# A change to a kernel

A Trainium2 kernel in raw Bass. Each change is traced through the code before it is run; then its result is given, and at the end why.

## The inputs

From the reference program:

~~~python
D_MODEL = 1024
BATCH = 1
SEQ = 256
DEPTH = 2
HEAD_DIM = 64
ROPE_THETA = 10000.0
EPS = 1e-6
Q_BLOCK = 128
A_HEADS = 4
MOBA_BLOCK = 256
MOBA_TOPK = 3
B_HEADS = 8
B_KV_HEADS = 2
WINDOW = 128
C_HEADS = 4
C_HALF = HEAD_DIM // 2
N_BRANCH = 3
D_FF = 2816
CONV_W = 3
A_W = A_HEADS * HEAD_DIM
B_QW = B_HEADS * HEAD_DIM
B_KVW = B_KV_HEADS * HEAD_DIM
C_W = C_HEADS * HEAD_DIM
IN_SIZES = (A_W, A_W, A_W, B_QW, B_KVW, B_KVW, C_W, C_W, C_W, N_BRANCH * D_MODEL)
IN_COLS = sum(IN_SIZES)
SPLIT_POINTS = tuple(np.cumsum(IN_SIZES)[:-1].tolist())
DEPTH_2 = 4
N_MIXERS = 3
RET_HEADS = 4
RET_DK = D_MODEL // RET_HEADS
RET_DV = 2 * RET_DK
RET_CHUNK = 128
GN_EPS = 1e-5
LRU_WIDTH = (5 * D_MODEL) // 4
LRU_BLOCKS = 10
LRU_BLOCK_DIM = LRU_WIDTH // LRU_BLOCKS
CONV_WIDTH = 4
LRU_C = 8.0
MLA_HEADS = 8
MLA_NOPE = 128
MLA_ROPE = 64
MLA_V = 128
MLA_Q_RANK = 384
MLA_KV_RANK = 256
ATTN_BLOCK = 128
D_FF_2 = 4 * D_MODEL
ROPE_BASE = 10000.0
LN_EPS = 1e-5
RMS_EPS = 1e-6
def setup_inputs(seed=0):
    out = dict(first_inputs(seed))
    for name, value in second_inputs(seed + 1).items():
        if name != "x":
            out[name + "_2"] = value
    return out
def setup_inputs(seed=0):
    import zlib
    import numpy as np
    out = dict(_drawn_inputs(seed))
    spreads = {}
    factors = {'qn_a': 8.0,
     'kn_a': 8.0,
     'qn_b': 8.0,
     'kn_b': 8.0,
     'sinks': 7.847,
     'qn_c': 4.759,
     'kn_c': 4.295,
     'subln': 4.365,
     'mlp_norm': 3.463,
     'conv_b': 5.791,
     'ret_gn_g_2': 8.0,
     'lru_conv_b_2': 8.0,
     'lru_b_a_2': 8.0,
     'lru_b_x_2': 8.0,
     'mla_q_norm_2': 8.0,
     'mla_kv_norm_2': 8.0,
     'mla_w_uq_2': 3.663}
    for name, (base, spread) in spreads.items():
        noise = np.random.default_rng([zlib.crc32(name.encode()), seed]).standard_normal(out[name].shape)
        drawn = base * np.exp(spread * noise) if base else spread * noise
        out[name] = __import__('jax').numpy.asarray(drawn.astype(out[name].dtype))
    for name, factor in factors.items():
        out[name] = (out[name] * factor).astype(out[name].dtype)
    return out
~~~

## The kernel

This version passes the check below. Parts that the changes do not touch are left out, as marked.

~~~python
from contextlib import ExitStack, contextmanager
import numpy as np
import concourse.bass as bass
from concourse import mybir
ALU = mybir.AluOpType
ACT = mybir.ActivationFunctionType
F32 = mybir.dt.float32
F32R = mybir.dt.float32r
I32 = mybir.dt.int32
AX = mybir.AxisListType.X
P = 128
S = 256
TT = S // P
# ... lines 14 to 20 stand in the diff
ALPHA = (2.0 * 4) ** 0.25
A_H, B_H, B_KV, C_H = 4, 8, 2, 4
# ... lines 23 to 37 left out
C_ID = 0
# ... lines 39 to 44 left out
C_INV = C_SS32 + TT * 32
C_LAM = C_INV + 2
C_ALL = C_LAM + DEPTH
PF_ATTN, PF_MLP, PF_CB, PF_CW = 0, 8, 16, 60
PF = 192
G_RET, G_LCW, G_LCB, G_BA, G_BX, G_LAM, G_QN, G_KN = 0, 32, 72, 82, 92, 102, 112, 115
G_ALL = 117
NORMS = 8
LN_G, LN_B = 0, NORMS * DT
T_QA, T_KA, T_QB, T_KB, T_QC, T_KC, T_SUB = 0, 64, 128, 192, 256, 288, 320
T_SINK, T_L = 384, 392
T_ALL = 520
def shape_constants():
# ... lines 58 to 65 left out
    for dim, cc, ss in ((HD, C_CC64, C_SS64), (32, C_CC32, C_SS32)):
        inv = (1.0 / (np.float32(10000.0) ** (np.arange(0, dim, 2, dtype=np.float32) / np.float32(dim)))).astype(np.float32)
        ang = np.arange(S, dtype=np.float32)[:, None] * inv[None, :]
# ... lines 69 to 76 left out
    c[:, C_INV + 1] = np.tile(inv, 4)
# ... lines 78 to 93 left out
    def at(self, turns, more=0):
# ... lines 95 to 128 left out
def plan():
    slots, banks, tabs, his = Ring(NSLOT), Ring(NBANK), Ring(1), Ring(1)
# ... lines 131 to 136 left out
    def bank(name, ns, hi=False):
        for n in ns:
            banks.take(name, n)
            if hi:
                his.take(name, n)
# ... lines 142 to 148 stand in the diff
            slot("w_in", [c])
# ... lines 150 to 204 left out
    def layer_norm(n):
        tabs.take("ln", n, weight=32)
        if n < 7:
            bank("ln", [(n, k) for k in range(4)], True)
# ... lines 209 to 222 left out
    def retention(n):
# ... lines 224 to 229 left out
        for h in range(4):
            bank(k + "o", [2 * h, 2 * h + 1])
            for c in (16 + 2 * h, 17 + 2 * h):
                slot(k + "w", [c])
# ... lines 234 to 239 stand in the diff
    mlp(0)
# ... lines 241 to 288 left out
def build(nc, I, out):
    slots, banks, tabs, his = plan()
    with ExitStack() as ctx:
        def sb(name, *shape, dt=F32):
            return ctx.enter_context(nc.sbuf_tensor(name, [P, *shape], dt))
# ... lines 294 to 299 left out
        x = sb("x", TT, D)
        xn = sb("xn", TT, D)
        spl = [sb(f"split{i}", 2 * DT * S, dt=F32R) for i in range(2)]
        con = sb("con", C_ALL)
        par = sb("par", DEPTH, PF)
# ... lines 305 to 315 stand in the diff
        acc = ctx.enter_context(nc.psum_tensor("acc", [P, TT, D], F32))
        def area(at, *shape):
            n = int(np.prod(shape))
            a = arena[:, at:at + n]
            if len(shape) == 2:
                return a.rearrange("p (a b) -> p a b", b=shape[1])
            if len(shape) == 3:
                return a.rearrange("p (a b c) -> p a b c", b=shape[1], c=shape[2])
            return a
        ident = con[:, C_ID:C_ID + P]
        causal = con[:, C_CAUSAL:C_CAUSAL + MAP]
# ... lines 327 to 337 stand in the diff
        v1 = area(3328, TT, QKV - ROPED)
# ... lines 339 to 391 left out
        slot_lo = [sem(f"slot_lo{r}") for r in range(NSLOT)]
# ... lines 393 to 399 stand in the diff
                 "ry_ready lru_nl lru_exp lru_ratio lru_root lru_gated lru_product lru_y kpe_copied mcT_ready ckv_squared ckv_var ckv_std cn_ready rope_w "
                 "mla_max mla_probs tab_full tab_free hi_out product_ready ln_var ln_std ln_scaled ln_gained turned_gained trig_ready stored").split()
        V = {n: sem(n) for n in names}
        block = ctx.enter_context(nc.Block())
        def full(eng, u, turns):
            eng.wait_ge(bank_full[u.r], u.uses.at(turns, 1))
# ... lines 406 to 415 left out
            def ahead(self, u, turns, last=None):
                self.upto(u.seq + AHEAD, turns, last)
# ... lines 418 to 424 left out
        def evacuated(eng, u, turns):
            eng.wait_ge(bank_read[u.r], u.uses.at(turns, 2))
        @block.sync
        def _(sp):
            def load(u, turns, *moves):
                sp.wait_ge(slot_lo[u.r], u.uses.at(turns, 1))
                for dst, src in moves:
                    sp.dma_start(dst, src).then_inc(slot_full[u.r], 16)
# ... lines 433 to 444 left out
            sp.dma_start(con[:, :], I["consts"]).then_inc(V["loaded"], 16)
            with sp.Fori(0, DEPTH) as L:
                t = {"L": L}
                def of(name):
# ... lines 449 to 454 stand in the diff
                put(slots["w_p", 3], t, rows(of("w_pc"), 0))
# ... lines 456 to 463 left out
                with sp.Fori(0, 4) as it:
                    for s in (1, 2):
                        step(s, {"L": L, "it": it}, it * 512)
                for s in (9, 10):
# ... lines 468 to 473 stand in the diff
                for k, w in enumerate(("ln_g_2", "ln_b_2")):
                    sp.dma_start(tab[:, k * D:(k + 1) * D],
                                 I[w][n // 2, n % 2, :].rearrange("(o d) -> o d", o=1).to_broadcast([P, D]))\
                        .then_inc(V["tab_full"], 16)
            def mlp(n):
                w1, w2 = I["mlp_w1_2"][n], I["mlp_w2_2"][n]
# ... lines 480 to 490 left out
            def retention(n):
# ... lines 492 to 495 left out
                sp.wait_ge(V["tab_free"], u.uses.at(t, 1))
                sp.dma_start(tab[:, 0:RH * MAP], I["decay"]).then_inc(V["tab_full"], 16)
# ... lines 498 to 538 left out
        def _(pe):
# ... lines 540 to 557 left out
            def wait(sem, value):
                flush()
                pe.wait_ge(sem, value)
# ... lines 561 to 566 left out
            def open_bank(u, turns):
                pe.wait_ge(bank_read[u.r], u.uses.at(turns, 1))
                return bank[u.r], bank_full[u.r]
# ... lines 570 to 638 left out
            def norm_transposes(us, turns, sem, count):
                opened = [None] * len(us)
                for tt in range(TT):
                    wait(sem, count + tt + 1)
# ... lines 643 to 658 left out
            pe.wait_ge(V["loaded"], 16)
            pe.wait_ge(V["rows_loaded"], ROWS_DMAS * 16)
            pe.wait_ge(V["zeroed"], 1)
            o, end = open_bank(banks["par", 0], {})
            for i in range(DEPTH):
# ... lines 664 to 673 stand in the diff
                    ab = pairs(m)
# ... lines 675 to 688 left out
            with pe.Fori(0, DEPTH) as L:
# ... lines 690 to 709 left out
                def probs(g, js, first):
# ... lines 711 to 714 left out
                    for j in range(len(js)):
                        src = sc1[:, g % 2, j if g < 3 else 2 * j, :]
# ... lines 717 to 759 left out
                for b, (ks, cs) in enumerate((((0, 1), (0,)), ((2, 3, 4, 5), (1, 2)), ((6, 7), (3,)))):
                    if b == 2:
                        wait(V["yc_ready"], L + 1)
# ... lines 763 to 778 left out
                def up(s, turns):
                    for gv in range(2):
                        two_tiles(slots["up", (s, gv)], banks["up", (s, gv)], turns,
# ... lines 782 to 787 stand in the diff
            in_sbuf("x0", t)
            def layer_norm(n):
                norm_transposes(normed(n), t, V["ln_scaled"], 2 * n)
# ... lines 791 to 796 left out
            def retention(n):
# ... lines 798 to 802 left out
                wait(V["rot_out"], (8, 19)[n])
# ... lines 804 to 926 left out
        def col(a, n=1):
            return stat[:, a:a + n]
# ... lines 929 to 938 left out
        LAM, LAM_E, NLAM, SUBG = 312, 314, 316, 320
        SP, SPA, SPE, SPZ, SPZ2, SPQ = 384, 394, 404, 414, 424, 434
        BN, MV, LVAR, LSTD, LR = 444, 480, 488, 490, 492
        C_SSQ, C_VAR, C_STD, C_R = 496, 500, 504, 508
        PROD, JUNK = 512, 576
# ... lines 944 to 981 left out
        def _(act):
            A = nc.scalar.activation
            def copy(o, i, u, func=ACT.Copy, **kw):
                return A(o, i, func, **kw).then_inc(bank_read[u.r], 1)
            def split(u, turns):
                act.wait_ge(slot_full[u.r], u.fills.at(turns, u.weight))
                act.wait_ge(slot_free[u.r], u.uses.at(turns, 1))
                A(whi[u.r][:, 0:u.cols], raw[u.r][:, 0:u.cols], ACT.Copy).then_inc(slot_hi[u.r], 1)
            weights = Splitter(split)
            act.dma_start(posi[:, :], I["positions_2"].to_broadcast([P, S])).then_inc(V["pos_loaded"], 16)
            act.dma_start(x[:, :, :], I["x"][0].rearrange("(t p) d -> p t d", p=P)).then_inc(V["x_loaded"], 16)
            for i in range(DEPTH):
                taps = I["conv_w"][i].rearrange("j (f p) -> (j f) p", p=P)
                for dst, src in ((prows[0:8, i, 0, :], I["attn_norm"][i].rearrange("(f p) -> f p", p=P)),
                                 (prows[8:16, i, 0, :], I["mlp_norm"][i].rearrange("(f p) -> f p", p=P)),
                                 (prows[16:60, i, 0, :], I["conv_b"][i].rearrange("(f p) -> f p", p=P)),
# ... lines 998 to 1027 stand in the diff
                    act.wait_ge(V["x_ready"], count + tt + 1)
                    A(xn[:, tt, :], x[:, tt, :], ACT.Square, accum_out=col(N_SSQ + tt)).then_inc(V["x_squared"], 1)
                    act.wait_ge(V["var_ready"], count + tt + 1)
                    A(col(N_STD + tt), col(N_VAR + tt), ACT.Sqrt).then_inc(V["std_ready"], 1)
# ... lines 1032 to 1040 left out
            def exps(maxed, probs, g, turns, count, scale, sc, sink=False):
# ... lines 1042 to 1044 left out
                for tt in range(TT):
                    c0, c1 = tt * P, (2 * tt + 1) * P
                    for j in range(4):
                        s = sc[:, g % 2, j, c0:c1]
                        i = A(s, s, ACT.Exp, bias=sm(g, 1, tt, j), scale=scale, accum_out=sm(g, 2, tt, j))
                i.then_inc(V[probs], 1)
            def hi_part(name, k, o, turns):
                u = banks[name, k]
                full(act, u, turns)
                k = k if isinstance(k, int) else k[1]
                A(o[0][:, 2 * k:2 * k + 2, :], bank[u.r][:, :].rearrange("p (a s) -> p a s", s=S), ACT.Copy)\
                    .then_inc(V["hi_out"], 1)
# ... lines 1057 to 1064 stand in the diff
                    A(o, qk[:, :, c:c + n], ACT.Square).then_inc(V["qk_squared"], 1)
                for c in range(9):
# ... lines 1067 to 1073 left out
                        squares(tmab[0][:, :, 0:512], QA1, 512, (0, 1))
                    if c == 6:
# ... lines 1076 to 1081 stand in the diff
                    weights.ahead(slots["w_in", 9 + n], t)
                    u = banks["g", n]
                    full(act, u, t)
# ... lines 1085 to 1159 left out
            def layer_norm(n, last=False):
                roots_next()
                for tt in range(TT):
                    act.wait_ge(V["ln_var"], 2 * n + tt + 1)
                    A(col(LSTD + tt), col(LVAR + tt), ACT.Sqrt).then_inc(V["ln_std"], 1)
                if not last:
                    for k in range(4):
                        act.wait_ge(V["turned_gained"], 4 * n + k + 1)
                        A(hT[0][:, 2 * k:2 * k + 2, :], gained[:, k, :, :], ACT.Copy).then_inc(V["hi_out"], 1)
            def mlp(n):
                w1, w2 = f"w1_{n}", f"w2_{n}"
# ... lines 1171 to 1191 left out
            def retention(n):
# ... lines 1193 to 1195 left out
                for c in range(8, 16):
                    weights.ahead(slots[k + "w", c], t)
                    if n == 0 and c == 8:
                        act.wait_ge(V["softplus_in"], 1)
                        A(col(SPE, LT), col(SPA, LT), ACT.Exp, scale=-1.0).then_inc(V["softplus_exp"], 1)
                    copies(k + "w", c, rv[:, :, (c - 8) * 256:(c - 7) * 256])
                for h in range(RH):
                    weights.ahead(slots[k + "w", 16 + 2 * h], t)
                    act.wait_ge(V["gn_var"], 4 * n + h + 1)
                    A(col(LSTD, 2), col(LVAR, 2), ACT.Sqrt).then_inc(V["gn_std"], 1)
# ... lines 1206 to 1209 left out
                for i in range(8):
# ... lines 1211 to 1216 stand in the diff
            layer_norm(0)
# ... lines 1218 to 1236 left out
            for g in range(2):
# ... lines 1238 to 1241 left out
                act.drain()
                A(lr[:, fs, :], la[:, fs, :], ACT.Square).then_inc(V["lru_exp"], 1)
# ... lines 1244 to 1304 left out
        def _(dve):
            T, TS, TTO = nc.vector.tensor_copy, nc.vector.tensor_scalar, nc.vector.tensor_tensor
            STT, RED = nc.vector.scalar_tensor_tensor, nc.vector.tensor_reduce
            def d():
                dve.drain()
# ... lines 1310 to 1314 left out
            def lo_part(name, k, o, turns):
                u = banks[name, k]
                dve.wait_ge(V["hi_out"], his[name, k].uses.at(turns, 1))
                k = k if isinstance(k, int) else k[1]
# ... lines 1319 to 1348 stand in the diff
            full(dve, u, {})
            for i in range(DEPTH):
                o = bank[u.r][:, i * PF:(i + 1) * PF]
                T(par[:, i, 0:60], o[:, 0:60])
# ... lines 1353 to 1365 stand in the diff
                nc.vector.reciprocal(col(r, n), col(std, n))
# ... lines 1367 to 1370 left out
            def rms_norm(name, turns, count, gain, first, added=None):
                for tt in range(TT):
# ... lines 1373 to 1375 left out
                    TS(col(N_VAR + tt), col(N_SSQ + tt), 1.0 / D, EPS, ALU.mult, ALU.add).then_inc(V["var_ready"], 1)
# ... lines 1377 to 1381 left out
                    TS(xn[:, tt, :], x[:, tt, :], col(N_R + tt), None, ALU.mult).then_inc(V["xn_ready"], 1)
                weights.upto(first, turns)
                for k in range(4):
# ... lines 1385 to 1391 left out
                    i.then_inc(bank_read[u.r], 1)
            def masked_max(name, ms, turns, sc, g, mask, scale, maxed, sink=None):
                for j, m in enumerate(ms):
                    u = banks[name, m]
                    full(dve, u, turns)
                    TTO(sc[:, g % 2, j, :], bank[u.r][:, 0:MAP], mask, ALU.add).then_inc(bank_read[u.r], 1)
# ... lines 1398 to 1401 left out
                if sink is None:
                    TS(sm(g, 1), sm(g, 0), -scale, None, ALU.mult).then_inc(V[maxed], 1)
                else:
# ... lines 1405 to 1409 left out
                    TS(sm(g, 1), sm(g, 0), -1.0, None, ALU.mult)
# ... lines 1411 to 1413 left out
            def lo_hidden(h, turns, r):
# ... lines 1415 to 1439 stand in the diff
                        u = banks["qkv", c]
                        full(dve, u, t)
                        for c0, n, o, at in chunk_parts(c):
# ... lines 1443 to 1448 stand in the diff
                ks = col(K_SSQ, 68).rearrange("p (t h) -> p t h", t=TT)
# ... lines 1450 to 1456 left out
                TS(kv[:, :, 18:34], ks[:, :, 18:34], 1.0 / 32, EPS, ALU.mult, ALU.add).then_inc(V["qk_var"], 1)
# ... lines 1458 to 1482 left out
                def values(g, js):
# ... lines 1484 to 1489 left out
                    if g >= 3:
# ... lines 1491 to 1496 left out
                        for tt in range(TT):
                            c0, c1 = tt * P, (2 * tt + 1) * P
# ... lines 1499 to 1551 left out
                def lo_merged(f):
                    dve.wait_ge(V["hi_out"], his["merged", f].uses.at(t, 1))
                    TTO(mrgs[1][:, 2 * f:2 * f + 2, :], mrg[:, f, :].rearrange("p (a s) -> p a s", s=S),
                        f32(mrgs[0][:, 2 * f:2 * f + 2, :]), ALU.subtract).then_inc(V["merged"], 1)
                for b in range(3):
# ... lines 1557 to 1560 left out
                    for f in range(4):
# ... lines 1562 to 1565 left out
                        TTO((mt1 if b else mrg)[:, f, :], bank[u.r][:, :],
                            gat[:, 8 * b + 2 * f:8 * b + 2 * f + 2, :].rearrange("p a s -> p (a s)"),
                            ALU.mult).then_inc(bank_read[u.r], 1)
                        if b == 2:
                            d()
                            TTO(mrg[:, f, :], mrg[:, f, :], mt1[:, f, :], ALU.add).then_inc(V["merge_added"], 1)
                            if f:
                                lo_merged(f - 1)
                lo_merged(3)
                weights.ahead(slots["w_p", 3], t)
                for c in range(4):
                    weights.ahead(slots["w_out", c], t)
                rms_norm("n2", t, L * 4 + 2, PF_MLP, slots["up", (0, 0)].seq, L * 4)
                last = slots["down", 11].seq
                def step(s, turns, n):
                    for gv in range(2):
# ... lines 1582 to 1593 left out
                        i.then_inc(bank_read[u.r], 1)
# ... lines 1595 to 1607 left out
            def copies(name, k, dst):
                u = banks[name, k]
                full(dve, u, t)
                T(dst, bank[u.r][:, :].rearrange("p (a s) -> p a s", s=dst.shape[-1])).then_inc(bank_read[u.r], 1)
            def turn_x(name, keys):
                for k in keys:
                    lo_part(name, k, hT, t)
            def layer_norm(n, last=False):
                def variance(tt):
                    dve.wait_ge(V["acc_full"], 8 + 2 * n + tt + 1)
                    STT(out=xn[:, tt, :], in0=x[:, tt, :], scalar=ALPHA, in1=acc[:, tt, :], op0=ALU.mult, op1=ALU.add)
                    d()
                    for h in range(2):
                        nc.vector.bn_stats(col(BN + 12 * tt + 6 * h, 6), xn[:, tt, h * 512:(h + 1) * 512])
                    d()
                    nc.vector.bn_aggr(col(MV + 2 * tt, 2), col(BN + 12 * tt, 12))
                    d()
                    TS(col(LVAR + tt), col(MV + 2 * tt + 1), LN_EPS, None, ALU.add).then_inc(V["ln_var"], 1)
                def scaled(tt):
                    dve.wait_ge(V["ln_std"], 2 * n + tt + 1)
                    nc.vector.reciprocal(col(LR + tt), col(LSTD + tt))
                    d()
                    TS(xn[:, tt, :], xn[:, tt, :], col(MV + 2 * tt), col(LR + tt), ALU.subtract, ALU.mult)\
                        .then_inc(V["ln_scaled"], 1)
                variance(0)
                variance(1)
                scaled(0)
                scaled(1)
                if not last:
                    def lo(k):
                        dve.wait_ge(V["hi_out"], his["ln", (n, k)].uses.at(t, 1))
                        TTO(hT[1][:, 2 * k:2 * k + 2, :], gained[:, k, :, :], f32(hT[0][:, 2 * k:2 * k + 2, :]),
                            ALU.subtract).then_inc(bank_read[banks["ln", (n, k)].r], 1)
                    for k in range(4):
                        u = banks["ln", (n, k)]
                        full(dve, u, t)
                        for j in range(2):
                            f = n * DT + 2 * k + j
                            i = TS(gained[:, k, j, :], bank[u.r][:, j * S:(j + 1) * S],
                                   parl[:, LN_G + f:LN_G + f + 1], parl[:, LN_B + f:LN_B + f + 1], ALU.mult, ALU.add)
                        i.then_inc(V["turned_gained"], 1)
                        if k:
                            lo(k - 1)
                    lo(3)
                else:
                    d()
                dve.wait_ge(V["tab_full"], tabs["ln", n].fills.at(t, 32))
                TTO(x[:, 0, :], xn[:, 0, :], tab[:, 0:D], ALU.mult)
                d()
                TTO(x[:, 0, :], x[:, 0, :], tab[:, D:2 * D], ALU.add)
                dve.wait_ge(V["ln_gained"], n + 1)
                dve.drain().then_inc(V["x_ready"], 1)
                dve.drain().then_inc(V["tab_free"], 1)
            def mlp(n):
                w1, w2 = f"w1_{n}", f"w2_{n}"
                def step(s, turns):
# ... lines 1664 to 1667 left out
                    if s:
                        weights.ahead(slots[w2, s], turns)
                    lo_hidden(his[f"hid{n}", s], turns, s % 3)
                step(0, t)
                with dve.Fori(0, 4) as it, weights.loop(slots[w1, 1].seq, 6):
                    for s in (1, 2, 3):
                        step(s, {"it": it})
                for s in (13, 14, 15):
                    step(s, t)
                weights.ahead(slots[w2, 16], t)
            def project(name, n):
                for c in range(n):
                    weights.ahead(slots[name, c], t)
            def softplus():
                TS(col(SPZ, LT), parg[:, G_LAM:G_LAM + LT], -1.0, None, ALU.mult)
                d()
                TTO(col(SPA, LT), parg[:, G_LAM:G_LAM + LT], col(SPZ, LT), ALU.max).then_inc(V["softplus_in"], 1)
                dve.wait_ge(V["softplus_exp"], 1)
                TS(col(SPZ2, LT), col(SPE, LT), 2.0, None, ALU.add)
# ... lines 1687 to 1717 left out
            def retention(n):
# ... lines 1719 to 1733 left out
                for h in range(RH):
# ... lines 1735 to 1748 left out
                    for tt, u in enumerate(us):
                        TS(ro[:, tt, h * RDV:(h + 1) * RDV], bank[u.r][:, :], col(MV + 2 * tt), col(LR + tt),
                           ALU.subtract, ALU.mult).then_inc(bank_read[u.r], 1)
                    weights.ahead(slots[k + "w", 17 + 2 * h], t)
                weights.ahead(slots[k + "wo", 0], t)
                def lo(i):
                    dve.wait_ge(V["hi_out"], his[k + "t", i].uses.at(t, 1))
                    TTO(ryT[1][:, 2 * i:2 * i + 2, :], rg[:, 2 * i:2 * i + 2, :], f32(ryT[0][:, 2 * i:2 * i + 2, :]),
                        ALU.subtract).then_inc(V["ry_ready"], 1)
                for c in range(16, 24):
                    evacuated(dve, banks[k + "w", c], t)
                for i in range(8):
                    u = banks[k + "t", i]
                    full(dve, u, t)
                    for j in range(2):
                        f = 2 * i + j
                        last = STT(out=rg[:, f, :], in0=bank[u.r][:, j * S:(j + 1) * S],
                                   scalar=parg[:, G_RET + 16 * n + f:G_RET + 16 * n + f + 1], in1=rg[:, f, :],
                                   op0=ALU.mult, op1=ALU.mult)
                    last.then_inc(bank_read[u.r], 1)
                    if i:
# ... lines 1770 to 1775 stand in the diff
            layer_norm(0)
            mlp(0)
            layer_norm(1)
            for c in range(5):
                weights.ahead(slots["lw", c], t)
                u = banks["lw", c]
                dve.wait_ge(V["conv_scaled"], 44 + c + 1)
                for sh in (1, 2, 3):
                    for j in range(2):
                        f = 2 * c + j
                        tap = G_LCW + 10 * (3 - sh) + f
# ... lines 1787 to 1790 left out
                last.then_inc(bank_read[u.r], 1)
# ... lines 1792 to 1821 left out
            for g in range(2):
                fs = slice(5 * g, 5 * g + 5)
                dve.wait_ge(V["hi_out"], his["lru", g].uses.at(t, 1))
                TTO(lyT[1][:, fs, :], lr[:, fs, :], f32(lyT[0][:, fs, :]), ALU.subtract).then_inc(V["lru_y"], 1)
            project("lwo", 5)
            layer_norm(2)
            mlp(1)
            layer_norm(3)
            for c in range(2):
                weights.ahead(slots["mw", c], t)
            dve.wait_ge(V["ckv_squared"], 1)
            TS(col(C_VAR, 2), col(C_SSQ, 2), 1.0 / QR, EPS, ALU.mult, ALU.add)
            TS(col(C_VAR + 2, 2), col(C_SSQ + 2, 2), 1.0 / KVR, EPS, ALU.mult, ALU.add).then_inc(V["ckv_var"], 1)
# ... lines 1835 to 1843 left out
            for i in range(3):
# ... lines 1845 to 1850 left out
                last.then_inc(bank_read[u.r], 1)
            for f in range(3):
                n = 2 if f < 2 else 1
                dve.wait_ge(V["hi_out"], his["mc", f].uses.at(t, 1))
                TTO(mcT[1][:, 2 * f:2 * f + n, :], mcg[:, 2 * f:2 * f + n, :], f32(mcT[0][:, 2 * f:2 * f + n, :]),
                    ALU.subtract).then_inc(V["mcT_ready"], 1)
            for i in range(4):
                weights.ahead(slots["muq", i], t)
            def values_out(i):
# ... lines 1860 to 1862 left out
                T(mv[:, tt, g * 512:(g + 1) * 512], bank[u.r][:, :]).then_inc(bank_read[u.r], 1)
# ... lines 1864 to 1873 left out
            for g in range(2):
# ... lines 1875 to 1877 left out
                for tt in range(TT):
                    u = banks["my", 2 * g + tt]
                    full(dve, u, t)
                    TTO(y2[:, tt, g * 512:(g + 1) * 512].rearrange("p (h n) -> p h n", n=P),
                        bank[u.r][:, :].rearrange("p (h n) -> p h n", n=P), spread(sm(g, 4, tt), 4, P), ALU.mult)\
                        .then_inc(bank_read[u.r], 1)
            for i in range(4):
                lo_part("mt", i, yT2, t)
            project("mwo", 4)
            layer_norm(4)
            mlp(2)
            layer_norm(5)
            retention(1)
            layer_norm(6)
            mlp(3)
# ... lines 1893 to 1899 stand in the diff
                normed_rope(TTO, lambda: pool.drain(), QC1, 18, 16, 32, ((T_QC, 8), (T_KC, 8)), C_CC32, C_SS32, tmc)
# ... lines 1901 to 1916 left out
            def layer_norm(n):
                pool.wait_ge(V["ln_scaled"], 2 * n + 2)
                pool.wait_ge(V["tab_full"], tabs["ln", n].fills.at({}, 32))
                TTO(x[:, 1, :], xn[:, 1, :], tab[:, 0:D], ALU.mult)
                pool.drain()
                TTO(x[:, 1, :], x[:, 1, :], tab[:, D:2 * D], ALU.add).then_inc(V["ln_gained"], 1)
# ... lines 1923 to 1984 left out
~~~

## The check

Each version is built for the chip and then run in the instruction-level simulator with its race detector on. The run must end, and the outputs must be finite and agree with the reference within bounds. A version can fail by a data race, a semaphore race, a deadlock, NaN or inf, wrong values, a read of memory that it has not written, or a refusal by the build. The simulator fills memory that was never written with NaN and refuses most reads of bytes that still belong to an earlier tile.

## Change 1, to the kernel above

~~~diff
--- before.py
+++ after.py
@@ -14,7 +14,7 @@
 D = 1024
 DT = D // P
 DEPTH = 2
-ROWS_DMAS = 5 * DEPTH + 10
+ROWS_DMAS = 5 * DEPTH
 HD = 64
 EPS = 1e-6
 LN_EPS = 1e-5
@@ -142,7 +142,7 @@
     def slot(name, ns, cols=SLOT):
         for n in ns:
             slots.take(name, n, weight=16).cols = cols
-    bank("par", range(3))
+    bank("par", [0])
     with both("L", DEPTH):
         bank("n1", range(4), True)
         for c in range(9):
@@ -234,6 +234,7 @@
                 bank(k + "w", [c])
         bank(k + "t", range(8), True)
         slot(k + "wo", range(8))
+    bank("par", [1, 2])
     bank("x0", range(4), True)
     retention(0)
     layer_norm(0)
@@ -305,11 +306,12 @@
         parc = sb("parc", PF)
         parg = sb("parg", G_ALL)
         parl = sb("parl", P)
-        tok = sb("tok", DEPTH, T_ALL)
         tokc = sb("tokc", T_ALL)
         trig = sb("trig", 4, S)
         stat = sb("stat", 1024)
         posi = sb("posi", S, dt=I32)
+        posf, ang, whole = (sb(name, S) for name in ("posf", "ang", "whole"))
+        grow, lnrow = sb("grow", P), sb("lnrow", P)
         arena = sb("arena", 17408)
         zeros = sb("zeros", 512, dt=mybir.dt.bfloat16)
         bank = [ctx.enter_context(nc.psum_tensor(f"bank{r}", [P, 512], F32)) for r in range(NBANK)]
@@ -327,11 +329,6 @@
         band = con[:, C_BAND:C_BAND + MAP]
         cosr, sinr, cos4, sin4 = (trig[:, i, :] for i in range(4))
         prows = area(0, DEPTH, 2, P)
-        grow = area(512, P)
-        lnrow = area(640, P)
-        ang = area(1024, 4, S)
-        turn = area(2048, 4, S)
-        posf = area(3072, S)
         qk = area(0, TT, ROPED)
         sc1 = area(0, 2, 4, MAP)
         mt1 = area(0, 4, 512)
@@ -393,7 +390,7 @@
         slot_free = [sem(f"slot_free{r}") for r in range(NSLOT)]
         bank_full = [sem(f"bank_full{r}") for r in range(NBANK)]
         bank_read = [sem(f"bank_read{r}") for r in range(NBANK)]
-        names = ("loaded pos_loaded x_loaded rows_loaded tok_loaded zeroed angles_ready softplus_in softplus_exp lam_in lam_exp "
+        names = ("loaded pos_loaded x_loaded rows_loaded grows_loaded tok_loaded zeroed angles_ready softplus_in softplus_exp lam_in lam_exp "
                  "x_squared var_ready std_ready xn_ready qk_squared qk_var qk_std qk_scaled roped_ab roped_c "
                  "scores_max probs diff_ready yc_var yc_std yc_ready branches_added merge_added merged acc_full x_ready "
                  "conv_scaled silu_done hid_ready hid_used relu_done rot_out gn_var gn_std "
@@ -449,6 +446,13 @@
                     return I[name][bass.ds(L, 1)].rearrange("o a b -> (o a) b")
                 for c in range(21):
                     put(slots["w_in", c], t, columns(of("w_in"), c * 256))
+                    if c == 5:
+                        for at, n, name in ((T_QA, 64, "qn_a"), (T_KA, 64, "kn_a"), (T_QB, 64, "qn_b"), (T_KB, 64, "kn_b"),
+                                            (T_QC, 32, "qn_c"), (T_KC, 32, "kn_c"), (T_SUB, 64, "subln"), (T_SINK, 8, "sinks"),
+                                            (T_L, 32, "lam_q1"), (T_L + 32, 32, "lam_q2"), (T_L + 64, 32, "lam_k1"),
+                                            (T_L + 96, 32, "lam_k2")):
+                            sp.dma_start(tokc[:, at:at + n], I[name][bass.ds(L, 1)]
+                                          .to_broadcast([P, n])).then_inc(V["tok_loaded"], 16)
                 put(slots["w_p", 0], t, rows(of("w_pa"), 0))
                 put(slots["w_p", 1], t, rows(of("w_pb"), 0))
                 put(slots["w_p", 2], t, rows(of("w_pb"), 256))
@@ -468,6 +472,18 @@
                     step(s, t)
                 put(slots["down", 11], t, rows(of("w_down"), 10 * 256))
             t = {}
+            for at, n, src in ((G_RET, 32, I["ret_gn_g_2"].rearrange("n (f p) -> (n f) p", p=P)),
+                               (G_LCW, 40, I["lru_conv_w_2"][0].rearrange("j (f p) -> (j f) p", p=P)),
+                               (G_LCB, 10, I["lru_conv_b_2"].rearrange("n (f p) -> (n f) p", p=P)),
+                               (G_BA, 10, I["lru_b_a_2"].rearrange("n (f p) -> (n f) p", p=P)),
+                               (G_BX, 10, I["lru_b_x_2"].rearrange("n (f p) -> (n f) p", p=P)),
+                               (G_LAM, 10, I["lru_lam_2"].rearrange("n (f p) -> (n f) p", p=P)),
+                               (G_QN, 3, I["mla_q_norm_2"].rearrange("n (f p) -> (n f) p", p=P)),
+                               (G_KN, 2, I["mla_kv_norm_2"].rearrange("n (f p) -> (n f) p", p=P))):
+                sp.dma_start(grow[at:at + n, :], src).then_inc(V["grows_loaded"], 16)
+            for at, name in ((LN_G, "ln_g_2"), (LN_B, "ln_b_2")):
+                sp.dma_start(lnrow[at:at + NORMS * DT, :], I[name].rearrange("n i (f p) -> (n i f) p", p=P))\
+                    .then_inc(V["grows_loaded"], 16)
             def layer_norm(n):
                 u = tabs["ln", n]
                 sp.wait_ge(V["tab_free"], u.uses.at(t, 1))
@@ -664,10 +680,6 @@
                 nc.tensor.transpose(o[:, i * PF:i * PF + 64], prows[0:64, i, 0, :], ident[0:64, 0:64])
                 mm_t = nc.tensor.transpose(o[:, i * PF + 64:(i + 1) * PF], prows[:, i, 1, :], ident)
             mm_t.then_inc(end, 1)
-            o, end = open_bank(banks["par", 1], {})
-            nc.tensor.transpose(o[:, 0:G_ALL], grow[0:G_ALL, :], ident[0:G_ALL, 0:G_ALL]).then_inc(end, 1)
-            o, end = open_bank(banks["par", 2], {})
-            nc.tensor.transpose(o[:, 0:P], lnrow, ident).then_inc(end, 1)
             def softmax_scores(name, ms, turns, pairs):
                 for m in ms:
                     o, end = open_bank(banks[name, m], turns)
@@ -782,6 +794,11 @@
                                   [banks["n2", k] for k in range(4)] if (s, gv) == (0, 0) else ())
                 mlp_loop(t, 2, up, "down", L * 11)
             t = {}
+            wait(V["grows_loaded"], 10 * 16)
+            o, end = open_bank(banks["par", 1], {})
+            nc.tensor.transpose(o[:, 0:G_ALL], grow[0:G_ALL, :], ident[0:G_ALL, 0:G_ALL]).then_inc(end, 1)
+            o, end = open_bank(banks["par", 2], {})
+            nc.tensor.transpose(o[:, 0:P], lnrow[:, :], ident).then_inc(end, 1)
             wait(V["x_ready"], 10)
             for k in range(4):
                 transposes(banks["x0", k], t, x, 2 * k)
@@ -998,30 +1015,10 @@
                                  (prows[60:64, i, 0, :], taps[P:P + 4, :]),
                                  (prows[:, i, 1, :], taps[0:P, :])):
                     act.dma_start(dst, src).then_inc(V["rows_loaded"], 16)
-            for at, n, src in ((G_RET, 32, I["ret_gn_g_2"].rearrange("n (f p) -> (n f) p", p=P)),
-                               (G_LCW, 40, I["lru_conv_w_2"][0].rearrange("j (f p) -> (j f) p", p=P)),
-                               (G_LCB, 10, I["lru_conv_b_2"].rearrange("n (f p) -> (n f) p", p=P)),
-                               (G_BA, 10, I["lru_b_a_2"].rearrange("n (f p) -> (n f) p", p=P)),
-                               (G_BX, 10, I["lru_b_x_2"].rearrange("n (f p) -> (n f) p", p=P)),
-                               (G_LAM, 10, I["lru_lam_2"].rearrange("n (f p) -> (n f) p", p=P)),
-                               (G_QN, 3, I["mla_q_norm_2"].rearrange("n (f p) -> (n f) p", p=P)),
-                               (G_KN, 2, I["mla_kv_norm_2"].rearrange("n (f p) -> (n f) p", p=P))):
-                act.dma_start(grow[at:at + n, :], src).then_inc(V["rows_loaded"], 16)
-            for at, name in ((LN_G, "ln_g_2"), (LN_B, "ln_b_2")):
-                act.dma_start(lnrow[at:at + NORMS * DT, :], I[name].rearrange("n i (f p) -> (n i f) p", p=P))\
-                    .then_inc(V["rows_loaded"], 16)
-            for at, n, name in ((T_QA, 64, "qn_a"), (T_KA, 64, "kn_a"), (T_QB, 64, "qn_b"), (T_KB, 64, "kn_b"),
-                                (T_QC, 32, "qn_c"), (T_KC, 32, "kn_c"), (T_SUB, 64, "subln"), (T_SINK, 8, "sinks"),
-                                (T_L, 32, "lam_q1"), (T_L + 32, 32, "lam_q2"), (T_L + 64, 32, "lam_k1"),
-                                (T_L + 96, 32, "lam_k2")):
-                act.dma_start(tok[:, :, at:at + n], I[name].rearrange("(o l) d -> o l d", o=1)
-                              .to_broadcast([P, DEPTH, n])).then_inc(V["tok_loaded"], 16)
             for r in range(NBANK):
                 act.sem_inc(bank_read[r], 1)
             def roots_next():
                 A(col(JUNK), con[:, C_LAM:C_LAM + 1], ACT.Sqrt)
-            act.wait_ge(V["angles_ready"], 1)
-            A(trig[:, :, :], turn, ACT.Sin).then_inc(V["trig_ready"], 1)
             def rms_norm(name, turns, count, gain, first):
                 roots_next()
                 for tt in range(TT):
@@ -1057,8 +1054,6 @@
             with act.Fori(0, DEPTH) as L:
                 t = {"L": L}
                 rms_norm("n1", t, L * 4, PF_ATTN, slots["w_in", 0].seq)
-                act.wait_ge(V["lam_in"], L + 1)
-                A(col(LAM_E, 2), col(LAM, 2), ACT.Exp).then_inc(V["lam_exp"], 1)
                 def squares(o, c, n, chunks):
                     for k in chunks:
                         evacuated(act, banks["qkv", k], t)
@@ -1076,6 +1071,8 @@
                         squares(tmab[1][:, :, :], QB1, 640, (3, 4, 5))
                     if c == 8:
                         squares(tmc[0][:, :, :], QC1, 512, (6, 7))
+                act.wait_ge(V["lam_in"], L + 1)
+                A(col(LAM_E, 2), col(LAM, 2), ACT.Exp).then_inc(V["lam_exp"], 1)
                 act.wait_ge(V["qk_var"], L + 1)
                 A(col(K_STD, 68), col(K_VAR, 68), ACT.Sqrt).then_inc(V["qk_std"], 1)
                 def gate(n):
@@ -1211,6 +1208,8 @@
                     evacuated(act, banks[k + "t", i], t)
                     A(ryT[0][:, 2 * i:2 * i + 2, :], rg[:, 2 * i:2 * i + 2, :], ACT.Copy).then_inc(V["hi_out"], 1)
                 project(k + "wo", 8)
+            act.wait_ge(V["angles_ready"], 1)
+            A(trig[:, :, :], trig[:, :, :], ACT.Sin).then_inc(V["trig_ready"], 1)
             weights.upto(slots["r0w", 0].seq, t)
             turn_x("x0", range(4))
             retention(0)
@@ -1319,30 +1318,6 @@
                 TTO(o[1][:, 2 * k:2 * k + 2, :], bank[u.r][:, :].rearrange("p (a s) -> p a s", s=S),
                     f32(o[0][:, 2 * k:2 * k + 2, :]), ALU.subtract).then_inc(bank_read[u.r], 1)
             nc.vector.memset(zeros[:, :], 0.0).then_inc(V["zeroed"], 1)
-            dve.wait_ge(V["pos_loaded"], 16)
-            dve.wait_ge(V["loaded"], 16)
-            T(posf, posi[:, :])
-            d()
-            for i in range(4):
-                TS(ang[:, i, :], posf, con[:, C_INV + i // 2:C_INV + i // 2 + 1], None, ALU.mult)
-            d()
-            for i in range(4):
-                TS(turn[:, i, :], ang[:, i, :], float(1 / (2 * np.pi)), 0.25 if i % 2 == 0 else 0.0, ALU.mult, ALU.add)
-            d()
-            magic = 1.5 * 2.0 ** 23
-            TS(turn, turn, magic, None, ALU.add)
-            d()
-            TS(turn, turn, -magic, None, ALU.add)
-            c1 = 6.28125
-            c2 = float(np.floor((2 * np.pi - c1) * 2 ** 20) / 2 ** 20)
-            for c in (c1, c2, 2 * np.pi - c1 - c2):
-                d()
-                STT(out=ang, in0=turn, scalar=-float(c), in1=ang, op0=ALU.mult, op1=ALU.add)
-            d()
-            for i in (0, 2):
-                TS(ang[:, i, :], ang[:, i, :], float(np.pi / 2), None, ALU.add)
-            d()
-            TS(turn, ang, 3.1415925, -3.1415925, ALU.min, ALU.max).then_inc(V["angles_ready"], 1)
             dve.wait_ge(V["x_loaded"], 16)
             dve.sem_inc(V["x_ready"], TT)
             u = banks["par", 0]
@@ -1353,13 +1328,6 @@
                 T(par[:, i, 60:188], o[:, 64:192])
                 last = T(par[:, i, 188:192], o[:, 60:64])
             last.then_inc(bank_read[u.r], 1)
-            u = banks["par", 1]
-            full(dve, u, {})
-            T(parg[:, :], bank[u.r][:, 0:G_ALL]).then_inc(bank_read[u.r], 1)
-            u = banks["par", 2]
-            full(dve, u, {})
-            T(parl[:, :], bank[u.r][:, 0:P]).then_inc(bank_read[u.r], 1)
-            d()
             def rstd(ssq, var, std, r, n, denom, eps, ready, rooted, count):
                 TS(col(var, n), col(ssq, n), 1.0 / denom, eps, ALU.mult, ALU.add).then_inc(V[ready], 1)
                 dve.wait_ge(V[rooted], count)
@@ -1415,25 +1383,11 @@
                 dve.wait_ge(V["hi_out"], h.uses.at(turns, 1))
                 TTO(hid[1][:, r, :, :], hq[:, r, :, :], f32(hid[0][:, r, :, :]), ALU.subtract)\
                     .then_inc(V["hid_ready"], 1)
-            dve.wait_ge(V["tok_loaded"], 16 * 12)
             with dve.Fori(0, DEPTH) as L:
                 t = {"L": L}
                 T(parc[:, :].rearrange("p (o n) -> p o n", o=1), par[:, bass.ds(L, 1), :])
                 d()
                 rms_norm("n1", t, L * 4, PF_ATTN, slots["w_in", 0].seq)
-                T(tokc[:, :].rearrange("p (o n) -> p o n", o=1), tok[:, bass.ds(L, 1), :])
-                T(col(SUBG + 32), con[:, bass.ds(L + C_LAM, 1)])
-                d()
-                TTO(col(PROD, 64), tokc[:, T_L:T_L + 64], tokc[:, T_L + 64:T_L + 128], ALU.mult)
-                TS(col(SUBG + 33), col(SUBG + 32), -1.0, 1.0, ALU.mult, ALU.add)
-                d()
-                RED(col(LAM, 2), col(PROD, 64).rearrange("p (a n) -> p a n", a=2), AX, ALU.add)\
-                    .then_inc(V["lam_in"], 1)
-                TS(tokc[:, T_SUB:T_SUB + 64], tokc[:, T_SUB:T_SUB + 64], col(SUBG + 33), None, ALU.mult)
-                dve.wait_ge(V["lam_exp"], L + 1)
-                TTO(col(NLAM), col(LAM_E + 1), col(LAM_E), ALU.subtract)
-                d()
-                TTO(col(NLAM), col(NLAM), col(SUBG + 32), ALU.subtract)
                 for c in range(9):
                     weights.ahead(slots["w_in", c], t)
                     if c % 2:
@@ -1443,6 +1397,19 @@
                             i = T(o[:, :, at:at + n],
                                   bank[u.r][:, :].rearrange("p (t n) -> p t n", t=TT)[:, :, c0:c0 + n])
                         i.then_inc(bank_read[u.r], 1)
+                dve.wait_ge(V["tok_loaded"], (L + 1) * (16 * 12))
+                T(col(SUBG + 32), con[:, bass.ds(L + C_LAM, 1)])
+                d()
+                TTO(col(PROD, 64), tokc[:, T_L:T_L + 64], tokc[:, T_L + 64:T_L + 128], ALU.mult)
+                TS(col(SUBG + 33), col(SUBG + 32), -1.0, 1.0, ALU.mult, ALU.add)
+                d()
+                RED(col(LAM, 2), col(PROD, 64).rearrange("p (a n) -> p a n", a=2), AX, ALU.add)\
+                    .then_inc(V["lam_in"], 1)
+                TS(tokc[:, T_SUB:T_SUB + 64], tokc[:, T_SUB:T_SUB + 64], col(SUBG + 33), None, ALU.mult)
+                dve.wait_ge(V["lam_exp"], L + 1)
+                TTO(col(NLAM), col(LAM_E + 1), col(LAM_E), ALU.subtract)
+                d()
+                TTO(col(NLAM), col(NLAM), col(SUBG + 32), ALU.subtract)
                 def gates_ahead(*ns):
                     for n in ns:
                         weights.ahead(slots["w_in", 9 + n], t)
@@ -1770,6 +1737,13 @@
                         lo(i - 1)
                 lo(7)
                 project(k + "wo", 8)
+            u = banks["par", 1]
+            full(dve, u, {})
+            T(parg[:, :], bank[u.r][:, 0:G_ALL]).then_inc(bank_read[u.r], 1)
+            u = banks["par", 2]
+            full(dve, u, {})
+            T(parl[:, :], bank[u.r][:, 0:P]).then_inc(bank_read[u.r], 1)
+            d()
             weights.upto(slots["r0w", 0].seq, t)
             turn_x("x0", range(4))
             retention(0)
@@ -1893,7 +1867,33 @@
             layer_norm(7, True)
         @block.gpsimd
         def _(pool):
-            TTO, T = nc.gpsimd.tensor_tensor, nc.gpsimd.tensor_copy
+            TTO, T, TS = nc.gpsimd.tensor_tensor, nc.gpsimd.tensor_copy, nc.gpsimd.tensor_scalar
+            pool.wait_ge(V["pos_loaded"], 16)
+            pool.wait_ge(V["loaded"], 16)
+            T(posf[:, :], posi[:, :])
+            magic = 1.5 * 2.0 ** 23
+            c1 = 6.28125
+            c2 = float(np.floor((2 * np.pi - c1) * 2 ** 20) / 2 ** 20)
+            for i in range(4):
+                pool.drain()
+                TS(ang[:, :], posf[:, :], con[:, C_INV + i // 2:C_INV + i // 2 + 1], None, ALU.mult)
+                pool.drain()
+                turns = trig[:, i, :]
+                TS(turns, ang[:, :], float(1 / (2 * np.pi)), 0.25 if i % 2 == 0 else 0.0, ALU.mult, ALU.add)
+                for c in (magic, -magic):
+                    pool.drain()
+                    TS(turns, turns, c, None, ALU.add)
+                for c in (c1, c2, 2 * np.pi - c1 - c2):
+                    pool.drain()
+                    TS(whole[:, :], turns, -float(c), None, ALU.mult)
+                    pool.drain()
+                    TTO(ang[:, :], ang[:, :], whole[:, :], ALU.add)
+                if i % 2 == 0:
+                    pool.drain()
+                    TS(ang[:, :], ang[:, :], float(np.pi / 2), None, ALU.add)
+                pool.drain()
+                i = TS(turns, ang[:, :], 3.1415925, -3.1415925, ALU.min, ALU.max)
+            i.then_inc(V["angles_ready"], 1)
             with pool.Fori(0, DEPTH) as L:
                 t = {"L": L}
                 pool.wait_ge(V["qk_scaled"], L + 1)
~~~

### Trace

1. Hunks in order.
- `ROWS_DMAS` goes from 20 to 10 (semaphore `rows_loaded`).
- The plan keeps `par` 0 first and takes `par` 1 and 2 before `x0` (bank ring).
- `tok` is dropped; `posf`, `ang`, `whole`, `grow`, `lnrow` become their own SBUF tensors; the arena views `grow`, `lnrow`, `ang`, `turn` and `posf` go.
- New semaphore `grows_loaded`.
- SP loads `tokc` after `w_in` 5 of each trip (`tok_loaded`), and `grow`/`lnrow` after the loop.
- PE transposes for `par` 1 and 2 move behind the loop.
- ACT loses the `grow`, `lnrow` and `tok` DMAs, and its early `angles_ready` wait and Sin; Sin returns after the loop, in place on `trig`.
- ACT's `lam_exp` step moves behind the squares.
- DVE loses the angle block with its waits on `pos_loaded` and `loaded`, and the `par` 1 and 2 copies, which move behind the loop; its lambda block moves behind the nine chunks.
- Pool computes the angles into `trig` before its loop.

2. Row counts. In `for i in range(DEPTH)` ACT issues `attn_norm`, `mlp_norm`, `conv_b`, `taps[P:P + 4]` and `taps[0:P]`: five for each i, ten in all. PE waits `ROWS_DMAS * 16` = 160, which is all of them. `grows_loaded` gets 8 + 2 = 10 DMAs, and PE waits 160. The `grow` rows run 0–31, 32–71, 72–81, 82–91, 92–101, 102–111, 112–114, 115–116: 117 = `G_ALL`, every row read is written. `lnrow` gets 64 + 64 rows. Full totals are awaited, so no partial DMA count can satisfy them.

3. Space. Removed: `tok`, 2 × 520 × 4 = 4160 bytes per partition. Added: 3 × 1024 + 2 × 512 = 4096 bytes. The sum shrinks by 64 bytes.

4. Bank order. The plan now takes `par` 0, the loop, `par` 1, `par` 2, `x0`. PE opens `par` 1, `par` 2, then `x0` after the loop; DVE drains them in the same order and each copy increments `bank_read[u.r]`. PE's `grows_loaded` wait depends only on SP DMAs that have no wait of their own, behind the last `put`. No cycle shows here. The ring's class body is left out, but the uses are counted per bank in plan order.

5. Does the `tokc` load of trip 1 overtake readers of trip 0? The DMAs sit behind `put(slots["w_in", 5])` on SP, whose `load` waits `slot_lo[u.r]` for the slot's previous occupant. That occupant should be an earlier `w_in` chunk of trip 1, whose low part comes after DVE's attention work of trip 0 if, as the names suggest, DVE makes it; the Splitter lines and `NSLOT` are left out. In trip 0 the DVE wait is 1 × 192 against 12 × 16 = 192; in trip 1 it is 384. Pool's gain reads wait `qk_scaled`, reached by DVE after its `tok_loaded` wait. No fault is shown; the order of the reload rests partly on unseen lines.

6. Lambda block order. DVE increments `lam_in` after chunk 8, then waits `lam_exp`. ACT waits `lam_in` after squares for c == 8 and before `qk_var`. The ACT squares need `evacuated(act, banks["qkv", k], t)`, which DVE or ACT supplies before DVE's `lam_exp` wait. Both sides keep the same order, so this does not lock. NLAM and the sub-norm gain are used only later, in the scores part.

7. Pool angles. Each dependent pair has a `pool.drain()` between, and the loop head drains before `ang` is rewritten. The name `i` is rebound only by the last line of a trip, after its uses. Operands are all SBUF, which GpSimd may reach. Splitting the multiply-add costs little: `c1` = 6.28125 has 8 significant bits and `c2` about 11, so products with turn counts up to about 41 are exact. Pool waits `pos_loaded` and `loaded` first. ACT's Sin waits `angles_ready`. Readers of `trig` belong to the retention and later parts; their lines are left out.

8. Removed waits: who still depended on them? DVE dropped `dve.wait_ge(V["loaded"], 16)`, yet reads `con` through the masks and `con[:, bass.ds(L + C_LAM, 1)]`. PE does `pe.wait_ge(V["loaded"], 16)`, transposes with `ident` and increments `bank_full`; DVE does `full(dve, u, {})` on `par` 0 before anything that reads `con`. That chain closes DVE's case.

9. The same question for ACT. `roots_next` is `A(col(JUNK), con[:, C_LAM:C_LAM + 1], ACT.Sqrt)`, a read of `con`. Before the change ACT passed `act.wait_ge(V["angles_ready"], 1)` first; DVE made that increment only after waiting `loaded`. That was ACT's order behind `sp.dma_start(con[:, :], I["consts"])`. Now the ACT stream is: `posi` DMA, `x` DMA, ten row DMAs, `act.sem_inc(bank_read[r], 1)` for each bank, then `with act.Fori(0, DEPTH) as L:` and `rms_norm("n1", ...)`. Its first statement is `roots_next()`, ahead of `act.wait_ge(V["x_ready"], count + tt + 1)`. The printed stream has no wait between. The elided lines 1032–1040 finish `rms_norm` and stand before `def exps`; whether a top-level wait hides there cannot be seen, and none on `loaded` is indicated.

10. Follow L = 0. SP issues the `con` load on its own queue; ACT issues its twelve DMAs without waiting for data. The Trainium skill's page "DMA: Bandwidth & Descriptors" puts a fixed cost near 2 µs on a transfer and says only the completion semaphore shows the data has landed. `con` also holds the identity, masks and rotary tables. ACT's Sqrt on column `C_LAM` therefore has no order against the write. The Trainium skill's architecture page says engines run in parallel and synchronize only through semaphores. Trip 1 is safe, since ACT has by then consumed work derived from `par` 0; only the first call is bare.

11. What does the stray read do? `col(JUNK)` is column 576 of `stat`, and no printed line reads it; the call only warms the Sqrt table. So the value, NaN included, does not reach an output, and a wrong-value failure does not follow. The access itself is a read against an unordered DMA write, on every schedule.

12. Weighing. Counts, space, banks, angles and lambda order hold on the printed lines; the `tokc` reload appears held by slot recycling. The certain fault is ACT's first `roots_next()` reading `con` while the constants load is unordered with it. The race detector is expected to report it as a data race; the alternative is that the simulator objects first to the unwritten bytes read as NaN.

Verdict before the run: it fails with a data race (chance of passing: 5 in 100).

### Result

The version failed with a data race.

~~~text
RaceCondition: Single-core race (core 0)
READ(con) without proper synchronization with prior op WRITE(con) that updates loaded to 16, but this READ only waited on loaded >= 0. The prior op is SDMA packets on HWDGE queue of SP (qSPDynamicHW) engines 0,1,2,3,4,5,6,7,8,9,10,11,12,13,14,15 (#0 on engine 0).
Prior Instruction I-52 :  SP DMACopy out=[dt.float32@con_set:[[1284, 128], [1, 1284]]] in=[dt.float32@in_consts_set:[[1284, 128], [1, 1284]]] queue=qSPDynamicHW mode=Copy oob_is_err=True cce_op=AluOpType.bypass single_packet=False ant_dge_precooked=True  update:S[loaded]+=16
Current Instruction I-10473 : ACT Activation out=[dt.float32@stat_set+576:[[1024, 128], [1, 1]]] in=[dt.float32@con_set+1282:[[1284, 128], [1, 1]], 0, 1, 0] func=ActivationFunctionType.Sqrt 
~~~

## Trying a fix

Step 9 found it. The read I-10473 is `roots_next()`: `con_set+1282` is `C_LAM`, since `C_ALL` is 1284, and `stat_set+576` is `JUNK`. The write I-52 raises `loaded` by 16; ACT waited for 0. ACT needs its own wait before its loop.

~~~diff
--- before.py
+++ after.py
@@ -1018,4 +1018,5 @@
             for r in range(NBANK):
                 act.sem_inc(bank_read[r], 1)
+            act.wait_ge(V["loaded"], 16)
             def roots_next():
                 A(col(JUNK), con[:, C_LAM:C_LAM + 1], ACT.Sqrt)
~~~

ACT now waits for the full 16 of the one load of `con` before its first `roots_next()`, and every later ACT read of `con` follows. The row DMAs and the bank increments stay ahead of the wait, and the printed load is issued before SP's loop, so no cycle is expected. No count or space changes. The remaining risk is a second fault behind the first: the `tokc` reload in trip 1, or a left-out reader of `trig`. Chance of passing: 86 in 100.

The patched version failed with a data race.

~~~text
RaceCondition: Single-core race (core 0)
READ(par) without proper synchronization with prior op WRITE(par) which is DVE instruction #2, but this READ is only synchronized with DVE instructions through #1.
Prior Instruction I-12413 : DVE TensorCopy wait:S[bank_full0]>=1 out=[dt.float32@par_set:[[384, 128], [1, 60]]] in=[dt.float32@bank0_set:[[512, 128], [1, 60]]] 
Current Instruction I-12424 : DVE TensorCopy out=[dt.float32@parc_set:[[192, 128], [1, 192]]] in=[dt.float32@par_set:R[DVE_tmp_12429][[384, 128], [1, 192]]] 
~~~

### A second try, on top of the first

The first fault is gone: the message no longer names `con`. A second one that it hid now shows, in DVE's own stream. I-12413, DVE instruction #2, is `T(par[:, i, 0:60], o[:, 0:60])` for i = 0, after the wait on `bank_full0`. I-12424 is the loop's first copy, from `par[:, bass.ds(L, 1), :]` into `parc`; it is ordered only behind #1. Before the change the copies of `par` 1 and 2 and one `d()` stood between. The change moved that `d()` behind the loop with them, and no printed drain or wait replaced it. A repair has to drain DVE after all six copies into `par` and before the loop; once suffices, since nothing printed writes `par` later. The moved `d()` stays for `parg` and `parl`.

~~~diff
--- before.py
+++ after.py
@@ -1330,4 +1330,5 @@
                 last = T(par[:, i, 188:192], o[:, 60:64])
             last.then_inc(bank_read[u.r], 1)
+            d()
             def rstd(ssq, var, std, r, n, denom, eps, ready, rooted, count):
                 TS(col(var, n), col(ssq, n), 1.0 / denom, eps, ALU.mult, ALU.add).then_inc(V[ready], 1)
~~~

The drain completes every write to `par` before either trip copies a row into `parc`. It waits for nothing from another engine and leaves all counts and the space total alone, so it adds no cycle. The lambda block keeps its inner drains. What remains is a further fault further on: the reload of `tokc` in trip 1 against readers of trip 0, or `NLAM` and `trig` readers in left-out lines. Chance of passing: 82 in 100.

The patched version passed the check.

The run confirms that both reported races are gone under the check; the patched version was not run on a chip. The patch cures the faults and keeps every part of the change. The wait holds ACT until the constants land, and the drain sits once before DVE's loop, not in each trip. The second try says that a repair has to drain DVE; that is too strict, since a DVE wait on a semaphore that the copies into `par` raise on completion would order them too. The forecasts' doubts about `tokc`, `NLAM` and `trig` rested on left-out lines.

## Why change 1 failed

In the passing kernel ACT first met `act.wait_ge(V["angles_ready"], 1)`, and DVE made that increment only after `dve.wait_ge(V["loaded"], 16)`; this indirect order went with the moved wait. The message shows the missing wait on `loaded`, and the rule is the one in step 10: only the full increment shows that the data has landed.

The second fault follows a rule of the same kind inside one engine: program order alone does not order a DVE read after an earlier DVE write. The Trainium skill's page on VectorE says a same-engine read-after-write needs a semaphore or similar order, and the check asks for it even with other copies in between. The moved `d()` used to give it. In the cases that page measured on trn2, one DVE instruction in between removed the stale read, and here three copies stand between. So a wrong value of `par` on a chip is not shown; the drain supplies the order that the rule and the check ask for.

On a chip the read of `con` would be just as unordered, but its result goes to a column that no printed line reads, so by the printed code only the checker objects (not run).

The trace in hindsight. Step 9 decided the first fault, by listing what ACT's removed wait had carried; step 10 gave the matching order of events. The counts of 10 row DMAs, 160, 192, 384 and 64 bytes recompute. The first result settles step 9's doubt about the left-out lines: no wait on `loaded` hides there. It also settles step 12's alternative: the race was reported first.

Steps 4 and 5 leaned on left-out ring and Splitter lines, step 7 on left-out readers of `trig`; the patched version passed with all of them as they were.

The trace missed one spot: the `d()` after the `parl` copy moved away with it. In trip 0 the three copies for `i = 1` still come between the writes of `par[:, 0, :]` and its read, and the run of the first try shows that the checker does not take them for order. Step 8 asked who still depended on the removed waits, but the same question was not put to the moved drain.

To carry over. When a wait or a drain is moved, list everything it ordered, including earlier loads ordered indirectly through the signalling engine and the engine's own earlier writes, then check the first read of each such buffer, even a dummy read whose result is discarded.
